# A change to a kernel

A Trainium2 kernel in raw Bass. Each change is traced through the code before it is run; then its result is given, and at the end why.

## The inputs

From the reference program:

~~~python
D_MODEL = 1024
BATCH = 1
SEQ = 256
DEPTH = 1
HEAD_DIM = 64
NSA_HEADS = 8
NSA_KV_HEADS = 2
NSA_GROUP = NSA_HEADS // NSA_KV_HEADS
SB_HEADS = 8
CMP_BLOCK = 32
CMP_STRIDE = 16
CMP_HIDDEN = HEAD_DIM
SEL_BLOCK = 64
SEL_TOPK = 16
WINDOW = 512
NSA_QBLOCK = 64
SB_QBLOCK = 128
N_BUCKETS = 32
MAX_DISTANCE = 128
D_FF = 4 * D_MODEL
EPS = 1e-6
FORCED_BONUS = 1e4
NEG_BLOCK = -1e9
NEG_LOGIT = -1e30
Q_A_W = NSA_HEADS * HEAD_DIM
KV_A_W = NSA_KV_HEADS * HEAD_DIM
GATE_A_W = NSA_HEADS * 3
SB_W = SB_HEADS * HEAD_DIM
IN_SPLITS = (Q_A_W, KV_A_W, KV_A_W, KV_A_W, KV_A_W, KV_A_W, KV_A_W, GATE_A_W, SB_W, SB_W, SB_W, D_MODEL, D_MODEL)
IN_WIDTH = Q_A_W + 6 * KV_A_W + GATE_A_W + 3 * SB_W + 2 * D_MODEL
MEM_LEN = 256
CHUNK = 128
SG_GROUPS = 8
SG_GROUP_DIM = 64
SG_WIDTH = SG_GROUPS * SG_GROUP_DIM
MLA_HEADS = 8
MLA_NOPE = 64
MLA_ROPE = 32
MLA_V = 64
MLA_QK = MLA_NOPE + MLA_ROPE
MLA_Q_RANK = 384
MLA_KV_RANK = 256
MLA_WIDTH = MLA_HEADS * MLA_V
MEM_HEADS = 4
COL_U = 0
def setup_inputs(seed=0):
    out = dict(first_inputs(seed))
    for name, value in second_inputs(seed + 1).items():
        if name != "x":
            out[name + "_2"] = value
    return out
def setup_inputs(seed=0):
    import zlib
    import numpy as np
    out = dict(_drawn_inputs(seed))
    spreads = {}
    factors = {'rel_bias': 3.27,
     'norm1_g': 8.0,
     'norm2_g': 5.325,
     'cmp_k_w1': 3.374,
     'cmp_k_w2': 3.211,
     'q_norm_g': 8.0,
     'k_norm_g': 8.0,
     'ffn1_norm_2': 2.901,
     'mix_norm_2': 2.846,
     'b_gate_2': 21.573,
     'sg_ln_g_2': 39.058,
     'sg_ln_b_2': 64.0,
     'mla_cq_norm_2': 8.0,
     'mla_ckv_norm_2': 8.0,
     'mla_q_norm_2': 8.0,
     'mla_k_norm_2': 8.0,
     'mem_norm_2': 8.0,
     'mem_q_norm_2': 8.0,
     'mem_k_norm_2': 8.0,
     'ffn2_norm_2': 10.623,
     'sg_b_2': 6.536}
    for name, (base, spread) in spreads.items():
        noise = np.random.default_rng([zlib.crc32(name.encode()), seed]).standard_normal(out[name].shape)
        drawn = base * np.exp(spread * noise) if base else spread * noise
        out[name] = __import__('jax').numpy.asarray(drawn.astype(out[name].dtype))
    for name, factor in factors.items():
        out[name] = (out[name] * factor).astype(out[name].dtype)
    return out
~~~

## The kernel

This version passes the check below. Parts that the changes do not touch are left out, as marked.

~~~python
from contextlib import ExitStack
import numpy as np
import concourse.bass as bass
from concourse import mybir
F32 = mybir.dt.float32
F32R = mybir.dt.float32r
I32 = mybir.dt.int32
ACT = mybir.ActivationFunctionType
ALU = mybir.AluOpType
AX = mybir.AxisListType
P = 128
T = 256
TT = T // P
D = 1024
KD = D // P
HD = 64
DFF, DFF2 = 4096, 2816
KF, KF2 = DFF // P, DFF2 // P
NEG = -1e30
EPS = 1e-6
N_CMP = 15
# ... lines 22 to 30 left out
SQ = 3
RING = 6
# ... lines 33 to 41 stand in the diff
PI_2 = 0.0019350051879882812
PI_3 = float(np.float32(TWO_PI - PI_1 - PI_2))
# ... lines 44 to 49 left out
def rot(cols):
    half = len(cols) // 2
# ... lines 52 to 56 left out
def stream_chunks():
# ... lines 58 to 66 left out
    half = [span(k * P) for k in range(4)]
# ... lines 68 to 190 left out
def plan_psum(proj, attn, long):
    where, used = {}, [0] * 8
    for names, banks in ((proj, [0, 1, 2]), (attn, [3, 4, 5, 6]), (long, [7])):
        for n, name in enumerate(names):
# ... lines 195 to 198 left out
    for m, b in enumerate(MIX_BANKS):
        where[f"mix2_{m}"] = (b, used[b])
        used[b] += 1
    return where
# ... lines 203 to 216 stand in the diff
    out += [f"cq{b}" for b in range(3)] + [f"ckv{b}" for b in range(2)] + ["kr"] + [f"qm{b}" for b in range(4)]
    out += ["kr_rot"]
# ... lines 219 to 252 left out
ROW_X, ROW_MEM, ROW_1, ROW_2, ROW_3, ROW_4 = range(6)
def build(nc, stream, ada, x_t, mem_t, cols_d, mats_d, buckets_d, table_d, pos_d, cmp_w2_d,
# ... lines 255 to 257 left out
    with ExitStack() as ctx:
        def sb(name, shape, dt=F32):
            return ctx.enter_context(nc.sbuf_tensor(name, shape, dt))
        def sem(name):
            return ctx.enter_context(nc.semaphore(name))
# ... lines 263 to 269 left out
        def R(ap):
            return bass.AP(rounded_view[ap.tensor.name], ap.offset, ap.ap)
# ... lines 272 to 277 left out
        ada_ring = sb("ada_ring", [P, ADA_RING, D])
        ada_acc = sb_split("ada_acc", [P, 2, D])
        mod = sb("mod", [P, 48])
# ... lines 281 to 287 left out
        u_lo = sb_split("u_lo", [P, KD, T])
# ... lines 289 to 304 left out
        mem_n, mem_squares, mem_n_lo = wide[:, 0:8, :], wide[:, 8:16, :], wide[:, 24:32, :]
# ... lines 306 to 312 left out
        qa = sb("qa", [P, 4, T])
# ... lines 314 to 345 left out
        sg_w = ada_ring[:, 1, :].rearrange("p (g t) -> p g t", t=P)
        sg_ln = ada_ring[:, 2, :].rearrange("p (w f) -> p w f", w=2)
# ... lines 348 to 351 left out
        ada_early = dict(zip(ADA_BY_POOL_QUEUE + ADA_BY_SP_QUEUE, spare))
        c_spread = flat(u[:, 4:8, :]).rearrange("p (k c) -> p k c", c=P)
        sg_stat = sb("sg_stat", [P, TT, 12])
        slot_full = [sem(f"slot_full{i}") for i in range(RING)]
        slot_used, slot_rounded, slot_split = sem("slot_used"), sem("slot_rounded"), sem("slot_split")
        slot_split_by_pool = sem("slot_split_by_pool")
        ada_full = [sem(f"ada_full{i}") for i in range(ADA_RING)]
        ada_early_full = {(j, k): sem(f"ada_early_full{j}{k}") for j in range(2) for k in range(KD)}
        ada_used, scale_summed = sem("ada_used"), sem("scale_summed")
# ... lines 361 to 367 stand in the diff
        c_tanh_ready = sem("c_tanh_ready")
        zeros_ready, lines_ready, sg_w_ready = sem("zeros_ready"), sem("lines_ready"), sem("sg_w_ready")
        squares_ready, k_squares_ready = sem("squares_ready"), sem("k_squares_ready")
        row_squares_ready, row_rinv_ready = sem("row_squares_ready"), sem("row_rinv_ready")
        row_gathering, row_gathered = sem("row_gathering"), sem("row_gathered")
        rinv_ready, normed = sem("rinv_ready"), sem("normed")
        u_normed, u_rounded, u_ready = sem("u_normed"), sem("u_rounded"), sem("u_ready")
        mod_ready, half_bias_ready = sem("mod_ready"), sem("half_bias_ready")
        gate_t_ready, tanh_ready = sem("gate_t_ready"), sem("tanh_ready")
        cmp_tanh_ready, cmp_rinv_ready, cmp_k_ready = sem("cmp_tanh_ready"), sem("cmp_rinv_ready"), sem("cmp_k_ready")
        sb_log_ready, softplus_ready, sb_logits_ready = sem("sb_log_ready"), sem("softplus_ready"), sem("sb_logits_ready")
        logits_ready, weights_raw, weights_ready = sem("logits_ready"), sem("weights_raw"), sem("weights_ready")
        merged_raw, merged_rounded, merged_ready = sem("merged_raw"), sem("merged_rounded"), sem("merged_ready")
        silu_ready = sem("silu_ready")
        hidden_raw, hidden_rounded, hidden_ready = sem("hidden_raw"), sem("hidden_rounded"), sem("hidden_ready")
        latent_ready, k_pe_ready = sem("latent_ready"), sem("k_pe_ready")
        rope_angle_ready, rope_ready = sem("rope_angle_ready"), sem("rope_ready")
        sg_var_ready, sg_dev_ready, sg_ln_ready = sem("sg_var_ready"), sem("sg_dev_ready"), sem("sg_ln_ready")
        sg_ready = sem("sg_ready")
        branches_added = sem("branches_added")
        gelu_ready, raw_gate_ready = sem("gelu_ready"), sem("raw_gate_ready")
        ones_ready = sem("ones_ready")
        act_step, dve_step = sem("act_step"), sem("dve_step")
# ... lines 391 to 407 left out
        def ada_steps_through(j):
            return (j + 1) * KD - ADA_EARLY
# ... lines 410 to 413 left out
        def splitter(split):
            at = {"next": 0}
            def ahead(name, reach=HALVES):
                while at["next"] < len(split_slots) and split_slots[at["next"]] < slot_at[name] + reach:
                    split(at["next"], split_slots[at["next"]])
                    at["next"] += 1
# ... lines 420 to 424 left out
        def mat(name):
            return mats[:, MAT[name], :]
# ... lines 427 to 443 left out
        def _(sp):
            def load(r, i):
                sp.dma_start(ring[:, r * SLOT * P:(r + 1) * SLOT * P], stream[i]).then_inc(slot_full[r], 16)
            def load_ada_early(j, k):
                sp.dma_start(ada_early[j, k], ada[j * KD + k]).then_inc(ada_early_full[j, k], 16)
# ... lines 449 to 459 stand in the diff
            sp.dma_start(mats[:, 2:, :], mats_d[:, 2:, :]).then_inc(loaded["mats"], 16)
            for r in range(4, RING):
                load(r, r)
            sp.dma_start(buckets, buckets_d).then_inc(loaded["bias_in"], 16)
            sp.dma_start(table[:, :], table_d).then_inc(loaded["bias_in"], 16)
            sp.dma_start(cmp_w2, cmp_w2_d).then_inc(loaded["small"], 16)
            for e, rr in enumerate((LO, HI)):
                sp.dma_start(kc_ext.rearrange("p w h t -> p (w h) t")[rr, :, T - e:T - e + 32],
                             cmp_pos_d[rr, :].unsqueeze(1).to_broadcast([HD, 4, 32])).then_inc(loaded["small"], 16)
            sp.dma_start(pos_i[:, :], pos_d).then_inc(loaded["pos"], 16)
            full(sp, "ada0b")
            for half, name in ((slice(0, 4), "mem"), (slice(4, 8), "mem_end")):
                sp.dma_start(mem_n[:, half, :], mem_t[:, half, :]).then_inc(loaded[name], 16)
            rounds = n_slots // RING
            with sp.Fori(1, rounds) as i:
                for r in range(RING):
                    sp.wait_ge(slot_used, i * RING + (r + 1 - RING))
                    load(r, i * RING + r)
            for n in range(rounds * RING, n_slots):
                sp.wait_ge(slot_used, n + 1 - RING)
                load(n % RING, n)
            for m in range(KD):
                evacuated(sp, f"f2d{m}")
                sp.dma_start(out_t[:, m, :], x[:, m, :]).then_inc(stored, 16)
            sp.wait_ge(stored, 16 * KD)
        @block.tensor
        def _(pe):
            at = {"chunk": 0, "owed": 0, "squares": 0}
            def mm(out, lhs, rhs, start=False, stop=False):
                return nc.tensor.matmul(out, lhs, rhs, start=start, stop=stop, skip_group_check=True)
            def claim(name):
                b, k = where[name]
                if k:
                    pe.wait_ge(bank_free[b], k)
                return psum[b]
            def done(ins, name):
                ins.then_inc(bank_full[where[name][0]], 1)
                slot_at[name] = max(at["chunk"] - 1, 0) // SLOT
# ... lines 498 to 531 left out
            def project_first(name, rhs, row):
# ... lines 533 to 536 left out
                for i in range(KD):
                    c = slice(i * P, (i + 1) * P)
                    pe.wait_ge(u_rounded, row * KD + i + 1)
# ... lines 540 to 543 left out
                for i in range(KD):
                    pe.wait_ge(u_ready, row * KD + i + 1)
                    ins = mm(ps[:, 0:T], w_hi[:, i * P:(i + 1) * P], R(lo[:, i, :]), stop=i == KD - 1)
                done(ins, name)
            def project_tokens(names, k, lhs, width, halfway=None, ready=None):
                ps = [claim(n) for n in names]
                hi, lo = lhs
                for i in range(k):
# ... lines 552 to 557 left out
                    for t in range(TT):
# ... lines 559 to 564 left out
                        if i == k - 1:
                            done(ins, names[t])
            def sum_squares(name, matrix, n=1):
                ps = claim("ss_" + name)
                for i in range(n):
                    q = at["squares"]
                    at["squares"] += 1
                    pe.wait_ge(squares_ready, q + 1)
                    ins = mm(ps[:, 0:T], mat(matrix), squares[:, q % SQ, :], i == 0, i == n - 1)
# ... lines 574 to 580 stand in the diff
                    pe.wait_ge(row_squares_ready, row * KD + i + 1)
                    ins = mm(ps[:, 0:T], mat("ones"), row_squares[:, i, :], stop=i == KD - 1)
                done(ins, name)
            def sum_row(name, row, src):
                ps = claim(name)
                for i in range(KD):
                    pe.wait_ge(row_squares_ready, row * KD + i + 1)
                    ins = mm(ps[:, 0:T], mat("ones"), src[:, i, :], i == 0, i == KD - 1)
                done(ins, name)
# ... lines 590 to 593 left out
            def ada_part(j):
                pe.wait_ge(ada_used, ada_steps_through(j))
                name = f"ada{j}"
                done(ada_columns(claim(name), j, 0), name)
            u_parts, hidden_parts, mem_parts = (u, u_lo), (hidden, hidden_lo), (mem_hi, mem_lo)
            def shift_block(k):
                pe.wait_ge(ada_early_full[0, k], 16)
                for half, c in enumerate("ab"):
                    name = f"ada0{c}"
                    ps = bank(name) if k else claim(name)
# ... lines 604 to 619 stand in the diff
            pe.wait_ge(loaded["bias_in"], 32)
            done(mm(claim("bias")[0:8, 0:512], table[:, :], buckets[:, :], True, True), "bias")
            pe.wait_ge(loaded["small"], 48)
            for n in ("kc", "vc", "ks", "kw"):
                project(n, KD, u_parts)
            pe.wait_ge(loaded["mats"], 16)
            sum_squares("ks", "halves")
# ... lines 627 to 640 stand in the diff
            for w, n in enumerate("kv"):
                evacuated(pe, n + "c" if n == "v" else "kc")
                name = f"cmp_hid_{n}"
                ps = claim(name)
                for i in range(CMP_CHUNKS):
                    chunk = at["chunk"]
# ... lines 647 to 680 left out
            def sb_logits(h):
# ... lines 682 to 686 left out
                mm(ps[:, T:T + P], mat("neg_suffix"), soft[:, T:T + P])
                mm(ps[:, 0:P], mat("ident"), mat("not_before"))
                mm(ps[:, T:T + P], mat("ident"), mat("not_before"), stop=True).then_inc(sb_logits_ready, 1)
            def sb_values(h):
                evacuated(pe, f"sbz{h}")
                name = f"sbo{h // 2}"
                ps = claim(name) if h % 2 == 0 else bank(name)
                w = sbw[:, h % 2, 3, :]
                mm(ps[:, 0:T], pair_v[:, 0, h, :], w[:, 0:T], h % 2 == 0)
# ... lines 696 to 702 stand in the diff
                                ("c", slice(P, T), slice(272, 528))):
                    ps = claim(f"nsa{i}{c}")
                    done(mm(ps[:, 0:k.stop - k.start], qa[:, b, q], kcat[:, s, k], True, True), f"nsa{i}{c}")
            def turn_block(ps, at_col, src):
                return nc.tensor.transpose(ps[:, at_col:at_col + P], src, mat("ident"))
            def nsa_turn(i):
                pe.wait_ge(weights_ready, i + 1)
                w = logit[:, 1 - i % 2, :]
                for br, c in enumerate("sw"):
# ... lines 712 to 735 left out
            for h in range(8):
                project(f"ma{h}", KD, u_parts)
                if h == 0:
                    cmp_turn()
                if h == 1:
# ... lines 741 to 748 stand in the diff
                if h == 7:
                    for n in ("vsw0", "vsw1", "ks", "kw", "qa0", "qa1", "qa2", "qa3", "cmp_out_v"):
# ... lines 751 to 756 left out
            nsa_scores(1)
# ... lines 758 to 764 stand in the diff
                if i < 6:
                    nsa_scores(i + 2)
            nsa_values(7)
            for m in range(KD):
                project(f"up_nsa{m}", 4, (attn_a, attn_a_lo1), (lambda i: evacuated(pe, f"nsao{i}")) if m == 0 else None)
                if m % 2:
                    sum_squares(f"mem_k{m // 2}", "ones")
                project(f"up_sb{m}", 4, (attn_b, attn_b_lo1), (lambda i: evacuated(pe, f"sbo{i}")) if m == 0 else None)
                if m == 0:
                    pe.wait_ge(loaded["mem_back"], 32)
# ... lines 775 to 778 left out
            project_tokens(["mem_v0", "mem_v1"], KD, mem_parts, 512, lambda: sum_gathered("x1_ss", ROW_1))
# ... lines 780 to 785 stand in the diff
                project_first(f"{p}g0", u_parts, row)
                sum_gathered(f"x{row - ROW_1 + 1}_ss", row)
# ... lines 788 to 930 left out
            for m in range(MIX_EARLY):
# ... lines 932 to 935 left out
                slot_at[f"mix2_{m}"] = (at["chunk"] - 1) // SLOT
# ... lines 937 to 940 left out
            swiglu("f2", ROW_4, KF + KF2)
        @block.gpsimd
        def _(pool):
            def load_ada(n):
                if n < ADA_EARLY + ADA_RING:
                    full(pool, "ada0b")
                else:
                    pool.wait_ge(ada_used, n - ADA_EARLY - ADA_RING + 1)
                pool.dma_start(ada_ring[:, (n - ADA_EARLY) % ADA_RING, :], ada[n]).then_inc(ada_full[(n - ADA_EARLY) % ADA_RING], 16)
            at = {"q": first_of_pool, "gathered": 0}
            for j, k in ADA_BY_POOL_QUEUE:
# ... lines 952 to 954 left out
            def split_slot(q):
                pool.wait_ge(slot_rounded, q + 1)
                w = slot_weights(split_slots[q])
                pool.tensor_tensor(R(w), w, R(slot_round(q)), ALU.subtract).then_inc(slot_split_by_pool, 1)
# ... lines 959 to 964 left out
            pool.dma_start(bias, bass.AP(bias_rows.tensor, bias_rows.offset, [[1, P], [512, 8], [1, T]])
                           ).then_inc(loaded["bias"], 16)
            pool.memset(bias_cmp[:, :, 0, :], NEG).then_inc(bias_cmp_filled, 1)
            pool.wait_ge(bias_cmp_filled, 1)
# ... lines 969 to 991 stand in the diff
                    q = at["q"]
                    at["q"] += 1
                    if by_pool(q):
                        split_slot(q)
            def gather_squares(row, last):
                for i in range(1, gathered_blocks(row)):
                    split_slots_until(f"{last}{i}")
                    pool.wait_ge(row_squares_ready, row * KD + i + 1)
                    ins = pool.tensor_tensor(row_squares[:, i, :], row_squares[:, i - 1, :], row_squares[:, i, :], ALU.add)
                    if i < gathered_blocks(row) - 1:
                        at["gathered"] += 1
                        ins.then_inc(row_gathering, 1)
# ... lines 1004 to 1012 stand in the diff
            split_slots_until("mb5")
            pool.wait_ge(logits_ready, 8)
# ... lines 1015 to 1020 stand in the diff
                               pattern=[[0, 8], [1, P]], channel_multiplier=-1).then_inc(sg_w_ready, 1)
            for row, last in ((ROW_2, "w2_"), (ROW_3, "f1d"), (ROW_4, "mix2_")):
                gather_squares(row, last)
            split_slots_until("f2d7")
        @block.scalar
        def _(act):
# ... lines 1027 to 1056 left out
            def row_square(dst, src, ready=None):
                for i in range(KD):
                    if ready:
                        ready(i)
                    a(dst[:, i, :], src[:, i, :], ACT.Square).then_inc(row_squares_ready, 1)
            def row_inv(name, reach=HALVES):
                n_row[0] += 1
                output(name, reach)
                free(a(log_ms[:, :], bank(name)[:, 0:T], ACT.Ln, scale=1.0 / D, bias=col("eps")), name)
                evacuated(act, name)
                a(row_rinv[:, :], log_ms[:, :], ACT.Exp, scale=-0.5).then_inc(row_rinv_ready, 1)
                act.wait_ge(row_rinv_ready, n_row[0])
            def round_row(row, hi, lo):
                for i in range(KD):
                    act.wait_ge(u_normed, (row - (row > ROW_2)) * KD + i + 1)
                    a(R(hi[:, i, :]), lo[:, i, :], ACT.Copy).then_inc(u_rounded, 1)
            def shift_row(row, shift, meanwhile=None):
                for i in range(KD):
                    if meanwhile and i in (2, 6):
                        ahead(meanwhile, i // 6)
                    act.wait_ge(u_normed, (row - (row > ROW_2)) * KD + i + 1)
                    a(R(u[:, i, :]), u_lo[:, i, :], ACT.Identity,
                      bias=mod[:, shift * 8 + i:shift * 8 + i + 1]).then_inc(u_rounded, 1)
# ... lines 1080 to 1089 left out
            act.wait_ge(loaded["cols"], 16)
            a(c_act[:, 0, :], cols[:, AT["c"]:AT["c"] + 8], ACT.Tanh, scale=0.5).then_inc(c_tanh_ready, 1)
# ... lines 1092 to 1104 stand in the diff
                output(f"vsw{t}")
                src = bank(f"vsw{t}")[:, 0:256].rearrange("p (r s d) -> p r s d", r=2, d=HD)
# ... lines 1107 to 1111 left out
            for w, n in enumerate(("kc", "vc")):
# ... lines 1113 to 1117 left out
                if w == 0:
                    act.wait_ge(loaded["mem"], 16)
                    act.wait_ge(loaded["mem_end"], 16)
                for i in range(4 * w, 4 * w + 4):
                    a(mem_squares[:, i, :], mem_n[:, i, :], ACT.Square).then_inc(row_squares_ready, 1)
            square("ks")
            square("kw")
            inv_rms("ks", HD, None)
# ... lines 1126 to 1140 stand in the diff
            for w, n in enumerate("kv"):
# ... lines 1142 to 1152 left out
            act.wait_ge(mem_stored, 32)
# ... lines 1154 to 1189 left out
            def nsa_exp(i):
                w = logit[:, 1 - i % 2, :]
                at = [w[:, 0:128], w[:, 128:256], w[:, 256:512], w[:, 512:768], w[:, 768:768 + N_CMP], w[:, 784:784 + N_CMP]]
# ... lines 1193 to 1244 left out
            act.wait_ge(hidden_raw, KF)
            round_hidden(KF - 1)
            def round_and_square(row, last, i, gain, after):
# ... lines 1248 to 1250 left out
                a(R(u[:, i, :]), x[:, i, :], ACT.Copy, scale=col(gain, i)).then_inc(u_rounded, 1)
                if after:
                    ahead(after)
                a(row_squares[:, i, :], x[:, i, :], ACT.Square).then_inc(row_squares_ready, 1)
# ... lines 1255 to 1376 left out
        def _(dve):
# ... lines 1378 to 1380 left out
            def split_slot(q, n):
# ... lines 1382 to 1385 left out
                v.tensor_tensor(R(w), w, R(slot_round(q)), ALU.subtract).then_inc(slot_split, 1)
# ... lines 1387 to 1409 left out
            def norm_row(hi, lo, src, gain, row, shift=None, meanwhile=None):
                dve.wait_ge(row_rinv_ready, row + 1)
                for i in range(KD):
                    v.scalar_tensor_tensor(out=lo[:, i, :], in0=src[:, i, :], scalar=gain[:, i:i + 1], in1=row_rinv[:, :],
                                           op0=ALU.mult, op1=ALU.mult).then_inc(u_normed, 1)
                if meanwhile:
                    meanwhile()
                for i in range(KD):
                    dve.wait_ge(u_rounded, row * KD + i + 1)
                    if shift is None:
                        ins = v.tensor_tensor(R(lo[:, i, :]), lo[:, i, :], R(hi[:, i, :]), ALU.subtract)
                    else:
                        ins = v.scalar_tensor_tensor(out=R(lo[:, i, :]), in0=lo[:, i, :], scalar=shift[:, i:i + 1],
                                                     in1=R(hi[:, i, :]), op0=ALU.add, op1=ALU.subtract)
                    ins.then_inc(u_ready, 1)
            def gains(name):
                return cols[:, AT[name]:AT[name] + KD]
            def ada_step():
                n = n_ada[0]
                n_ada[0] += 1
                j, k = (n + ADA_EARLY) // KD, n % KD
                first = k == 0
                r = n % ADA_RING
                dve.wait_ge(ada_full[r], 16 * (n // ADA_RING + 1))
                w = ada_ring[:, r, :]
                acc = ada_acc[:, j % 2, :]
                c = c_act[:, 1, k:k + 1]
                if first:
                    if j >= 4:
                        output(f"ada{j - 2}")
                    v.tensor_scalar(acc, w, c, None, ALU.mult).then_inc(ada_used, 1)
                else:
                    dve.wait_ge(ada_used, n)
                    v.scalar_tensor_tensor(out=acc, in0=w, scalar=c, in1=acc, op0=ALU.mult, op1=ALU.add).then_inc(ada_used, 1)
            def ada_bias(j):
                return cols[:, AT["ada_b"] + j * 8:AT["ada_b"] + (j + 1) * 8]
            def ada_scale(at, sums, j, gain, name):
# ... lines 1447 to 1449 left out
                v.tensor_tensor(at, at, gains(gain), ALU.mult).then_inc(mod_ready, 1)
            def ada_reduce(j):
                at, name = mod[:, j * 8:(j + 1) * 8], f"ada{j}"
                sums = bank(name)[:, 0:KD]
                if j == 4:
                    ada_scale(at, sums, j, "norm2_g", name)
                else:
                    output(name)
                    free(v.tensor_tensor(at, sums, ada_bias(j), ALU.add), name)
                    taken(name)
                    v.tensor_scalar(at, at, 0.5 if j == 2 else 1.0, None, ALU.mult).then_inc(mod_ready, 1)
            v.memset(mat("ones"), 1.0).then_inc(ones_ready, 1)
            v.memset(half_column[:, :], 0.5).then_inc(ones_ready, 1)
            dve.wait_ge(c_tanh_ready, 1)
            step(v.scalar_tensor_tensor(out=c_act[:, 1, :], in0=c_act[:, 0, :], scalar=1.0, in1=cols[:, AT["c"]:AT["c"] + 8],
                                        op0=ALU.add, op1=ALU.mult))
            v.tensor_scalar(c_spread, c_act[:, 1, :].unsqueeze(2).to_broadcast([P, KD, P]), 0.5, None, ALU.mult).then_inc(c_spread_ready, 1)
            v.tensor_scalar(half_bias[:, :], cols[:, AT["b_gate_2"]:AT["b_gate_2"] + 24], 0.5, None, ALU.mult).then_inc(half_bias_ready, 1)
            for k in range(KD):
                dve.wait_ge(ada_early_full[1, k], 16)
                w, acc, c = ada_early[1, k], ada_acc[:, 1, :], c_act[:, 1, k:k + 1]
                if k == 0:
                    v.tensor_scalar(acc, w, c, None, ALU.mult).then_inc(scale_summed, 1)
# ... lines 1473 to 1479 stand in the diff
                full(dve, name)
                kept = ada_acc[:, 0, half * 512:(half + 1) * 512].rearrange("p (i c) -> p i c", c=P)
                free(v.tensor_tensor(kept, bank(name)[:, :].rearrange("p (i c) -> p i c", c=P),
# ... lines 1483 to 1488 stand in the diff
            free(ins, "ada1")
# ... lines 1490 to 1512 stand in the diff
            for n, off in (("ks", 0), ("kw", P)):
# ... lines 1514 to 1516 left out
                for s, rr in enumerate((LO, HI)):
                    for first, dst in ((0, off), (P, late)):
                        ins = v.scalar_tensor_tensor(out=kcat[rr, s, dst:dst + P], in0=bank(n)[rr, first:first + P],
                                                     scalar=col("k_slc_norm" if n == "ks" else "k_win_norm", 0, rr),
# ... lines 1521 to 1541 stand in the diff
                ahead(f"sbz{h}")
                dve.wait_ge(sb_log_ready, h + 1)
                w = sbw[:, h % 2, :, :]
                step(v.scalar_tensor_tensor(out=w[:, 2, :], in0=bank(f"sbz{h}")[:, 0:384], scalar=0.0, in1=w[:, 1, :],
                                            op0=ALU.max, op1=ALU.add))
# ... lines 1547 to 1549 left out
            for h in range(8):
# ... lines 1551 to 1566 left out
                if h == 2:
                    ahead("ss_cmp")
                    dve.wait_ge(cmp_rinv_ready, 1)
                    for s, rr in enumerate((LO, HI)):
                        ins = v.scalar_tensor_tensor(out=kcat[rr, s, T:T + N_CMP], in0=cmp_k[rr, 0, 0:N_CMP],
                                                     scalar=col("k_cmp_norm", 0, rr), in1=cmp_k[rr, 3, 0:N_CMP],
                                                     op0=ALU.mult, op1=ALU.mult)
# ... lines 1574 to 1585 stand in the diff
                if i >= 2:
                    output(f"nsat{i - 2}c")
                early = w[:, 0:256].rearrange("p (r k) -> p r k", r=2)
                late = w[:, 256:768].rearrange("p (r k) -> p r k", r=2)
                def add(out, ps, b):
                    return v.scalar_tensor_tensor(out=out, in0=ps, scalar=HD ** -0.5, in1=b, op0=ALU.mult, op1=ALU.add)
# ... lines 1592 to 1621 left out
            dve.wait_ge(loaded["bias"], 16)
            dve.wait_ge(lines_ready, 2)
            dve.wait_ge(mem_stored, 32)
            nsa_logits(0)
            split_output(attn_b[:, 3, :], attn_b_lo1[:, 3, :], "sbo3")
# ... lines 1627 to 1633 stand in the diff
                if i and i % 2 == 0:
                    split_output(attn_a[:, i // 2 - 1, :], attn_a_lo1[:, i // 2 - 1, :], f"nsao{i // 2 - 1}")
# ... lines 1636 to 1640 left out
            def rest_of_merged(n, m, lo):
                dve.wait_ge(merged_rounded, n + 1)
                v.tensor_tensor(R(lo[:, m, :]), lo[:, m, :], R(merged[:, m, :]), ALU.subtract).then_inc(merged_ready, 1)
            def rest_of_hidden(n, i):
                dve.wait_ge(hidden_rounded, n + 1)
                v.tensor_tensor(R(hidden_lo[:, i, :]), hidden_lo[:, i, :], R(hidden[:, i, :]), ALU.subtract).then_inc(hidden_ready, 1)
            for m in range(KD):
# ... lines 1648 to 1655 left out
                v.tensor_tensor(merged_lo1[:, m, :], merged_lo1[:, m, :], part[:, m % 2, :], ALU.add).then_inc(merged_raw, 1)
# ... lines 1657 to 1662 left out
            def add_residual(name, m, gate, half=0, reach=True):
                if reach:
                    ahead(name)
# ... lines 1666 to 1672 stand in the diff
                taken(f"mix{i}")
            ahead("mem_v0", 1)
            norm_row(u, u_lo, x, mod[:, 32:40], ROW_1, mod[:, 24:32], lambda: ahead("mem_v0", 3))
            def rope_steps():
                dve.wait_ge(loaded["pos"], 16)
# ... lines 1678 to 1689 left out
                for r in range(4):
                    step(v.tensor_scalar(rope[:, r, :], rope[:, r, :], col("phase", r), None, ALU.add))
# ... lines 1692 to 1694 left out
                step(v.tensor_tensor(rope[:, :, :], rope[:, :, :], rope_n, ALU.add))
                yield
                v.tensor_scalar(rope[:, :, :], rope[:, :, :], PI_LIMIT, -PI_LIMIT, ALU.min, ALU.max).then_inc(rope_angle_ready, 1)
# ... lines 1698 to 1709 stand in the diff
                    v.scalar_tensor_tensor(out=R(u_lo[:, i, :]), in0=x[:, i, :], scalar=gain[:, i:i + 1], in1=R(u[:, i, :]),
                                           op0=ALU.mult, op1=ALU.subtract).then_inc(u_ready, 1)
# ... lines 1712 to 1722 left out
            def swiglu(p, row, before):
                dve.wait_ge(row_rinv_ready, row + 1)
                for m in range(KF2):
# ... lines 1726 to 1732 left out
                    dve.wait_ge(silu_ready, before - KF + m + 1)
# ... lines 1734 to 1743 left out
            for first, n, last, sums, meanwhile in ((0, 3, "cq2", "ss_cq", "ckv1"), (3, 2, "ckv1", "ss_ckv", "qm0")):
# ... lines 1745 to 1747 left out
                for i in range(first, first + n):
# ... lines 1749 to 1752 left out
                    v.tensor_tensor(R(lo), lo, R(z), ALU.subtract).then_inc(latent_ready, 1)
# ... lines 1754 to 1761 left out
            v.tensor_tensor(kr[:, 1, :], kr[:, 1, :], part[:, 0, :], ALU.add).then_inc(k_pe_ready, 1)
# ... lines 1763 to 1795 left out
            def sg_norm():
                ahead("su3")
                dve.wait_ge(sg_dev_ready, 1)
                dve.wait_ge(loaded["sg"], 48)
                for t in range(TT):
# ... lines 1801 to 1803 left out
                    v.tensor_tensor(s, s, sg_ln[:, 1, :], ALU.add).then_inc(sg_ln_ready, 1)
# ... lines 1805 to 1845 left out
            def spatial_output(b, c):
# ... lines 1847 to 1854 left out
                if c == TT - 1:
                    taken(name)
                    step(v.tensor_copy(R(attn_a[:, b, :]), attn_a_lo2[:, b, :]))
                    v.tensor_tensor(R(attn_a_lo2[:, b, :]), attn_a_lo2[:, b, :], R(attn_a[:, b, :]), ALU.subtract).then_inc(sg_ready, 1)
            def add_branch(m):
                taken(f"br_b{m}")
                v.tensor_tensor(merged_lo2[:, m, :], merged_lo2[:, m, :], part[:, m % 2, :], ALU.add).then_inc(branches_added, 1)
# ... lines 1862 to 1889 left out
            for m in range(KD):
                gate_branch(part[:, m % 2, :], 2 * KD + m, f"br_c{m}", False)
                evacuated(dve, f"br_c{m}")
                v.tensor_tensor(merged_lo2[:, m, :], merged_lo2[:, m, :], part[:, m % 2, :], ALU.add).then_inc(merged_raw, 1)
# ... lines 1894 to 1960 left out
~~~

## The check

Each version is built for the chip and then run in the instruction-level simulator with its race detector on. The run must end, and the outputs must be finite and agree with the reference within bounds. A version can fail by a data race, a semaphore race, a deadlock, NaN or inf, wrong values, a read of memory that it has not written, or a refusal by the build. The simulator fills memory that was never written with NaN and refuses most reads of bytes that still belong to an earlier tile.

## Change 1, to the kernel above

~~~diff
--- before.py
+++ after.py
@@ -33,9 +33,9 @@
 HALVES = 4
 ADA_RING = 3
 ADA_EARLY = 16
-ADA_BEFORE_MEM, ADA_OVER_MEM = 21, 29
-ADA_BY_POOL_QUEUE = ((0, 0), (1, 0), (1, 1), (0, 2), (0, 3), (1, 5), (0, 4), (0, 5), (0, 7))
-ADA_BY_SP_QUEUE = ((0, 1), (1, 2), (1, 3), (1, 4), (1, 6), (1, 7), (0, 6))
+ADA_BEFORE_STORE, ADA_LATE = 28, 40
+ADA_BY_POOL_QUEUE = ((1, 0), (1, 1), (1, 3), (1, 4), (1, 5), (0, 3), (1, 6), (0, 6), (0, 7))
+ADA_BY_SP_QUEUE = ((1, 2), (0, 0), (0, 1), (0, 2), (0, 4), (0, 5), (1, 7))
 BIG = 12582912.0
 TWO_PI = 6.283185307179586
 PI_1 = 6.28125
@@ -203,14 +203,15 @@
 def proj_names():
     out = ["x_ss"]
     out += ["vsw0", "vsw1", "vsb0", "vsb1", "ga", "bias", "kc", "vc", "ks", "kw"]
-    out += [f"qa{b}" for b in range(4)] + ["kb0", "kb1", "mem_ss", "kb2", "kb3"] + [f"qb{b}" for b in range(4)]
-    out += ["ada2", "cmp_hid_k", "cmp_hid_v", "ada3", "ma0", "cmp_turn_k", "cmp_turn_v"]
-    out += ["ga_turn", "ma1", "cmp_out_k", "cmp_out_v", "ma2", "ma3", "ma4", "ma5", "ada4", "ma6", "ma7"]
-    out += ["mb0", "ada5"] + [f"mb{b}" for b in range(1, 8)]
+    out += [f"qa{b}" for b in range(4)] + ["mem_ss"] + [f"kb{b}" for b in range(4)] + [f"qb{b}" for b in range(4)]
+    out += ["ada2", "cmp_hid_k", "cmp_hid_v", "ma0", "cmp_turn_k", "cmp_turn_v"]
+    out += ["ga_turn", "ma1", "cmp_out_k", "cmp_out_v", "ma2", "ada3", "ma3", "ma4", "ma5", "ma6", "ma7"]
+    out += ["mb0", "ada4"] + [f"mb{b}" for b in range(1, 8)]
     for m in range(KD):
         out += [f"up_nsa{m}", f"up_sb{m}"]
     out += [f"mix{m}" for m in range(KD)]
-    out += [f"w1_{m}" for m in range(KF)] + [f"w2_{m}" for m in range(KD)]
+    out += [f"w1_{m}" for m in range(10)] + ["ada5"] + [f"w1_{m}" for m in range(10, KF)]
+    out += [f"w2_{m}" for m in range(KD)]
     def swiglu(p):
         return [f"{p}{w}{m}" for m in range(KF2) for w in "gu"] + [f"{p}d{m}" for m in range(KD)]
     out += swiglu("f1")
@@ -361,7 +362,7 @@
         bank_full = [sem(f"bank_full{b}") for b in range(8)]
         bank_free = [sem(f"bank_free{b}") for b in range(8)]
         loaded = {n: sem(f"loaded_{n}") for n in ("x", "x_end", "mem", "mem_end", "mem_back", "cols", "mats", "bias_in", "small", "pos", "sg", "bias")}
-        mem_stored = sem("mem_stored")
+        mem_stored, mem_summed = sem("mem_stored"), sem("mem_summed")
         c_spread_ready, shift_ready, ident_loaded = sem("c_spread_ready"), sem("shift_ready"), sem("ident_loaded")
         bias_stored, bias_cmp_filled = sem("bias_stored"), sem("bias_cmp_filled")
         stored = sem("stored")
@@ -449,11 +450,11 @@
             sp.dma_start(cols[:, :], cols_d).then_inc(loaded["cols"], 16)
             for half, name in ((slice(0, 4), "x"), (slice(4, 8), "x_end")):
                 sp.dma_start(x[:, half, :], x_t[:, half, :]).then_inc(loaded[name], 16)
-            for part_and_chunk in ADA_BY_SP_QUEUE[:4]:
+            for part_and_chunk in ADA_BY_SP_QUEUE[:5]:
                 load_ada_early(*part_and_chunk)
             sp.dma_start(mats[:, MAT["ident"], :], mats_d[:, MAT["ident"], :]).then_inc(ident_loaded, 16)
             load(0, 0)
-            for part_and_chunk in ADA_BY_SP_QUEUE[4:]:
+            for part_and_chunk in ADA_BY_SP_QUEUE[5:]:
                 load_ada_early(*part_and_chunk)
             for r in range(1, 4):
                 load(r, r)
@@ -574,7 +575,7 @@
                 done(ins, "ss_" + name)
             def sum_gathered(name, row):
                 ps = claim(name)
-                pe.wait_ge(row_gathered, row - ROW_1 + 2)
+                pe.wait_ge(row_gathered, row - ROW_1 + 1)
                 n = gathered_blocks(row)
                 mm(ps[:, 0:T], mat("ones"), row_squares[:, n - 1, :], True)
                 for i in range(n, KD):
@@ -604,16 +605,13 @@
                     ins = mm(ps[:, :], c_spread[:, k, :], ada_early[0, k][:, half * 512:(half + 1) * 512], k == 0, k == KD - 1)
                     if k == KD - 1:
                         done(ins, name)
-            pe.wait_ge(c_spread_ready, 1)
-            shift_block(0)
             pe.wait_ge(ones_ready, 2)
             sum_row("x_ss", ROW_X, merged)
-            for k in range(1, 5):
+            pe.wait_ge(c_spread_ready, 1)
+            for k in range(KD):
                 shift_block(k)
             pe.wait_ge(scale_summed, KD)
             done(ada_columns(claim("ada1"), 1, 0), "ada1")
-            for k in range(5, KD):
-                shift_block(k)
             project_tokens(["vsw0", "vsw1"], KD, u_parts, 256, ready=lambda i: pe.wait_ge(u_ready, ROW_X * KD + i + 1))
             project_tokens(["vsb0", "vsb1"], KD, u_parts, 512)
             project("ga", KD, u_parts)
@@ -627,14 +625,13 @@
             for b in range(4):
                 project(f"qa{b}", KD, u_parts)
                 sum_squares(f"qa{b - 1}" if b else "kw", "halves")
+            ps = claim("mem_ss")
+            pe.wait_ge(mem_summed, 3)
+            done(mm(ps[:, 0:T], mat("ones"), mem_squares[:, 0, :], True, True), "mem_ss")
             for b in range(4):
                 project(f"kb{b}", KD, u_parts)
                 if b == 0:
                     sum_squares("qa3", "halves")
-                if b == 1:
-                    ps = claim("mem_ss")
-                    pe.wait_ge(row_gathered, 1)
-                    done(mm(ps[:, 0:T], mat("ones"), mem_squares[:, 0, :], True, True), "mem_ss")
             for b in range(4):
                 project(f"qb{b}", KD, u_parts)
             ada_part(2)
@@ -696,7 +693,6 @@
                 ins = mm(ps[:, P:T], pair_v[:, 1, h, :], w[:, T:T + P], stop=h % 2 == 1)
                 if h % 2 == 1:
                     done(ins, name)
-            ada_part(3)
             def nsa_scores(i):
                 b, s = i // 2, i % 2
                 for c, q, k in (("a", slice(0, P), slice(0, 272)), ("b", slice(P, T), slice(0, 272)),
@@ -741,8 +737,7 @@
                     cmp_out()
                 if h == 2:
                     cmp_sum()
-                if h == 5:
-                    ada_part(4)
+                    ada_part(3)
                 if h < 7:
                     sb_scores(h + 1)
                 sb_logits(h)
@@ -758,7 +753,7 @@
             for i in range(8):
                 project(f"mb{i}", KD, u_parts)
                 if i == 0:
-                    ada_part(5)
+                    ada_part(4)
                 if i:
                     nsa_values(i - 1)
                 nsa_turn(i)
@@ -780,6 +775,8 @@
             project_first("w1_0", u_parts, ROW_1)
             for m in range(1, KF):
                 project(f"w1_{m}", KD, u_parts)
+                if m == 9:
+                    ada_part(5)
             for m in range(KD):
                 project(f"w2_{m}", KF, hidden_parts, (lambda i: pe.wait_ge(hidden_ready, i + 1)) if m == 0 else None)
             def swiglu(p, row, before):
@@ -969,23 +966,13 @@
             pool.wait_ge(loaded["bias"], 16)
             for t, seen in enumerate((P // CMP_STRIDE - 1, N_CMP)):
                 pool.tensor_copy(bias_cmp[:, :, t, 0:seen], backwards(bias, (seen - 1) * CMP_STRIDE, seen, CMP_STRIDE)).then_inc(lines_ready, 1)
-            for n in range(ADA_EARLY + ADA_RING, ADA_BEFORE_MEM):
-                load_ada(n)
-            pool.wait_ge(row_squares_ready, (ROW_MEM + 1) * KD)
-            for n in (4, 2, 1):
-                ins = pool.tensor_tensor(mem_squares[:, 0:n, :], mem_squares[:, 0:n, :], mem_squares[:, n:2 * n, :], ALU.add)
-                if n > 1:
-                    at["gathered"] += 1
-                    ins.then_inc(row_gathering, 1)
-                    pool.wait_ge(row_gathering, at["gathered"])
-            ins.then_inc(row_gathered, 1)
-            for n in range(ADA_BEFORE_MEM, ADA_OVER_MEM):
+            for n in range(ADA_EARLY + ADA_RING, ADA_BEFORE_STORE):
                 load_ada(n)
             pool.wait_ge(u_rounded, (ROW_MEM + 1) * KD)
             pool.dma_start(mem_parts_kept[0], R(mem_n)).then_inc(mem_stored, 16)
             pool.wait_ge(u_ready, (ROW_MEM + 1) * KD)
             pool.dma_start(mem_parts_kept[1], R(mem_n_lo)).then_inc(mem_stored, 16)
-            for n in range(ADA_OVER_MEM, 48):
+            for n in range(ADA_BEFORE_STORE, ADA_LATE + ADA_RING):
                 load_ada(n)
             def split_slots_until(name):
                 while at["q"] < len(split_slots) and split_slots[at["q"]] < slot_at[name] + HALVES:
@@ -1004,9 +991,6 @@
                         pool.wait_ge(row_gathering, at["gathered"])
                 ins.then_inc(row_gathered, 1)
             split_slots_until("mb0")
-            pool.wait_ge(ada_used, ada_steps_through(5))
-            pool.dma_start(sg_w[:, :, :], sg_w_d).then_inc(loaded["sg"], 16)
-            pool.dma_start(sg_ln[:, :, :], sg_ln_d).then_inc(loaded["sg"], 16)
             evacuated(pool, "sbz7")
             pool.wait_ge(mem_stored, 32)
             pool.dma_start(R(mem_hi), mem_parts_kept[0]).then_inc(loaded["mem_back"], 16)
@@ -1015,6 +999,11 @@
             pool.dma_start(R(mem_lo), mem_parts_kept[1]).then_inc(loaded["mem_back"], 16)
             gather_squares(ROW_1, "mix")
             split_slots_until("mem_v1")
+            for n in range(ADA_LATE + ADA_RING, 48):
+                load_ada(n)
+            pool.wait_ge(ada_used, ada_steps_through(5))
+            pool.dma_start(sg_w[:, :, :], sg_w_d).then_inc(loaded["sg"], 16)
+            pool.dma_start(sg_ln[:, :, :], sg_ln_d).then_inc(loaded["sg"], 16)
             pool.dma_start(sg_b, sg_b_d).then_inc(loaded["sg"], 16)
             pool.wait_ge(loaded["sg"], 48)
             pool.affine_select(out=sg_w[:, :, :], in_=sg_w[:, :, :], compare_op=ALU.is_ge, fill=0.0, base=0,
@@ -1092,13 +1081,11 @@
             nc.scalar.preload_act_table_set("natural_log_exp_and_others")
             act.wait_ge(loaded["x"], 16)
             row_square(merged, x, lambda i: act.wait_ge(loaded["x_end"], 16) if i == KD // 2 else None)
-            ahead("x_ss", 1)
-            row_inv("x_ss", 1)
+            row_inv("x_ss", 0)
             ahead("x_ss", HALVES)
+            act.wait_ge(shift_ready, 2)
             for i in range(KD):
                 act.wait_ge(u_normed, ROW_X * KD + i + 1)
-                if i % 4 == 0:
-                    act.wait_ge(shift_ready, i // 4 + 1)
                 a(R(u[:, i, :]), u_lo[:, i, :], ACT.Identity, bias=mod[:, i:i + 1]).then_inc(u_rounded, 1)
             act.wait_ge(zeros_ready, 4)
             for t in range(TT):
@@ -1126,15 +1113,14 @@
             for b in range(4):
                 square(f"qa{b}")
                 inv_rms(f"qa{b - 1}" if b else "kw", HD, (lambda: taken((None, "ks", "kw", "qa0")[b])) if b else None)
+            act.wait_ge(u_normed, (ROW_X + 1) * KD)
+            row_inv("mem_ss")
             inv_rms("qa3", HD, lambda: taken("qa1"))
             for b in range(4):
                 output(f"kb{b}")
                 ps = bank(f"kb{b}")
                 a(pair_k[LO, 2 * b, :], ps[LO, 0:T], ACT.Copy)
                 free(a(pair_k[HI, 2 * b + 1, :], ps[HI, 0:T], ACT.Copy), f"kb{b}")
-                if b == 1:
-                    act.wait_ge(u_normed, (ROW_X + 1) * KD)
-                    row_inv("mem_ss")
             round_row(ROW_MEM, mem_n, mem_n_lo)
             for b in range(4):
                 copy(pair_q[:, b, :], f"qb{b}", scale=HD ** -0.5)
@@ -1473,7 +1459,8 @@
                 else:
                     dve.wait_ge(scale_summed, k)
                     v.scalar_tensor_tensor(out=acc, in0=w, scalar=c, in1=acc, op0=ALU.mult, op1=ALU.add).then_inc(scale_summed, 1)
-            ahead("x_ss", 1)
+                if k == KD - 2:
+                    ahead("x_ss", 1)
             dve.wait_ge(ident_loaded, 16)
             def shift_diagonal(half):
                 name = f"ada0{'ab'[half]}"
@@ -1483,6 +1470,10 @@
                                      mat("ident").unsqueeze(1).to_broadcast([P, 4, P]), ALU.mult), name)
                 evacuated(dve, name)
                 step(v.tensor_reduce(out=mod[:, 4 * half:4 * half + 4], in_=kept, axis=AX.X, op=ALU.add))
+            for half in range(2):
+                shift_diagonal(half)
+                at = slice(4 * half, 4 * half + 4)
+                v.tensor_tensor(mod[:, at], mod[:, at], ada_bias(0)[:, at], ALU.add).then_inc(shift_ready, 1)
             scale = mod[:, 8:16]
             full(dve, "ada1")
             ins = v.scalar_tensor_tensor(out=scale, in0=bank("ada1")[:, 0:KD], scalar=1.0, in1=ada_bias(1), op0=ALU.add, op1=ALU.add)
@@ -1490,23 +1481,19 @@
             evacuated(dve, "ada1")
             step(v.tensor_tensor(scale, scale, gains("norm1_g"), ALU.mult))
             dve.wait_ge(row_rinv_ready, ROW_X + 1)
+            dve.wait_ge(shift_ready, 2)
+            def first_low_part(i):
+                dve.wait_ge(u_rounded, ROW_X * KD + i + 1)
+                v.scalar_tensor_tensor(out=R(u_lo[:, i, :]), in0=u_lo[:, i, :], scalar=mod[:, i:i + 1], in1=R(u[:, i, :]),
+                                       op0=ALU.add, op1=ALU.subtract).then_inc(u_ready, 1)
             for i in range(KD):
                 v.scalar_tensor_tensor(out=u_lo[:, i, :], in0=x[:, i, :], scalar=mod[:, 8 + i:9 + i], in1=row_rinv[:, :],
                                        op0=ALU.mult, op1=ALU.mult).then_inc(u_normed, 1)
-            def shift_half(half):
-                shift_diagonal(half)
-                at = slice(4 * half, 4 * half + 4)
-                v.tensor_tensor(mod[:, at], mod[:, at], ada_bias(0)[:, at], ALU.add).then_inc(shift_ready, 1)
-                dve.wait_ge(shift_ready, half + 1)
-            shift_half(0)
-            for i in range(KD):
-                if i == 2:
-                    shift_half(1)
+                if i:
+                    first_low_part(i - 1)
                 if i == 4:
                     ahead("x_ss", 2)
-                dve.wait_ge(u_rounded, ROW_X * KD + i + 1)
-                v.scalar_tensor_tensor(out=R(u_lo[:, i, :]), in0=u_lo[:, i, :], scalar=mod[:, i:i + 1], in1=R(u[:, i, :]),
-                                       op0=ALU.add, op1=ALU.subtract).then_inc(u_ready, 1)
+            first_low_part(KD - 1)
             output("bias")
             free(v.tensor_copy(bias_line, bank("bias")[0:8, :]), "bias")
             dve.wait_ge(zeros_ready, 4)
@@ -1521,21 +1508,25 @@
                                                      in1=r[rr, first:first + P], op0=ALU.mult, op1=ALU.mult)
                 free(ins, n)
                 ada_step()
+            dve.wait_ge(row_squares_ready, (ROW_MEM + 1) * KD)
+            for i, n in enumerate((4, 2, 1)):
+                v.tensor_tensor(mem_squares[:, 0:n, :], mem_squares[:, 0:n, :], mem_squares[:, n:2 * n, :], ALU.add).then_inc(mem_summed, 1)
+                dve.wait_ge(mem_summed, i + 1)
             for b in range(4):
                 normalise(f"qa{b}", [qa[:, b, :]], "q_norm")
                 ada_step()
-            for b in range(4):
+            for b in range(2):
                 ahead(f"kb{b}")
                 ada_step()
-            norm_row(mem_n, mem_n_lo, mem_n, gains("mem_norm_2"), ROW_MEM, None, lambda: ahead("qb0"))
+            def between_the_parts():
+                ahead("kb3")
+                ada_step()
+            norm_row(mem_n, mem_n_lo, mem_n, gains("mem_norm_2"), ROW_MEM, None, between_the_parts)
             for b in range(3):
                 ahead(f"qb{b}")
                 ada_step()
             ada_reduce(2)
             for _ in range(3):
-                ada_step()
-            ada_reduce(3)
-            for _ in range(2):
                 ada_step()
             before = mat("before")
             def softplus(h):
@@ -1574,12 +1565,12 @@
                     ins.then_inc(cmp_k_ready, 1)
                 if h < 7:
                     softplus(h + 1)
-                for _ in range(2 if h < 6 else 1):
+                for _ in range(2 if h == 6 else 1):
                     ada_step()
                 if h and h % 2 == 0:
                     split_output(attn_b[:, h // 2 - 1, :], attn_b_lo1[:, h // 2 - 1, :], f"sbo{h // 2 - 1}")
-                if h == 5:
-                    ada_reduce(4)
+                if h == 4:
+                    ada_reduce(3)
             def nsa_logits(i):
                 h = i // 2 + 4 * (i % 2)
                 w, st = logit[:, 1 - i % 2, :], stats[:, i % 2, :, :]
@@ -1627,7 +1618,7 @@
             nsa_logits(1)
             dve.wait_ge(gate_t_ready, TT)
             nsa_scale(0)
-            ada_reduce(5)
+            ada_reduce(4)
             for i in range(8):
                 output(f"nsat{i}w")
                 free(v.tensor_copy(turned[:, i % 2, 1, 0:384], bank(f"nsat{i}w")[:, 0:384]), f"nsat{i}w")
@@ -1666,7 +1657,7 @@
                 full(dve, name)
                 free(v.scalar_tensor_tensor(out=x[:, m, :], in0=bank(name)[:, half * T:(half + 1) * T], scalar=gate, in1=x[:, m, :],
                                             op0=ALU.mult, op1=ALU.add), name)
-            dve.wait_ge(mod_ready, 4)
+            dve.wait_ge(mod_ready, 3)
             for m in range(KD):
                 add_residual(f"mix{m}", m, mod[:, 16 + m:17 + m])
             for i in range(KD):
@@ -1698,12 +1689,18 @@
                 yield
             steps = rope_steps()
             for m in range(KF):
+                if m < KD:
+                    ada_step()
                 taken(f"w1_{m}")
                 v.tensor_tensor(hidden_lo[:, m, :], part[:, m % 2, :], part[:, m % 2, :], ALU.mult).then_inc(hidden_raw, 1)
                 if m:
                     rest_of_hidden(m - 1, m - 1)
-                next(steps, None)
+                if m == 11:
+                    ada_reduce(5)
+                if m > 11:
+                    next(steps, None)
             rest_of_hidden(KF - 1, KF - 1)
+            dve.wait_ge(mod_ready, 4)
             def add_and_split(last, gate, gain, row, reach_later=False):
                 def low_part(i):
                     dve.wait_ge(u_rounded, row * KD + i + 1)
~~~

### Trace

1. Hunks in order.
 - Constants: 28 and 40 replace 21 and 29; pairs move between the two early-load tuples, and both are reordered.
 - `proj_names`: `mem_ss` moves before `kb0`, `ada3` after `ma2`, `ada4` after `mb0`, `ada5` after `w1_9`.
 - New semaphore `mem_summed`.
 - SP: five early loads precede the identity load.
 - PE: `row_gathered` target drops by one; all shift blocks precede `ada1`; `mem_ss`, `ada_part(3)`, `(4)` and `(5)` move.
 - Pool: the mem sum goes away; ring loads split at 28 and 43; the `sg_w` and `sg_ln` loads move after `mem_v1`.
 - ACT: both shift halves are awaited first; `row_inv("mem_ss")` moves.
 - DVE: shift diagonals come before the scale; the mem sum is added; ada steps and reductions are redistributed; the `mod_ready` waits become 3, then 4.

2. Early tuples. Part 0 holds chunks 3,6,7 (Pool) and 0,1,2,4,5 (SP). Part 1 holds 0,1,3,4,5,6 (Pool) and 2,7 (SP). That is sixteen distinct pairs, nine and seven as before, so `zip` with `spare` stays whole and every `ada_early_full[j, k]` gets one increment of 16. SP slices `[:5]` and `[5:]` cover seven.

3. DVE steps. ks and kw give 2, qa gives 6, two kb give 8, `between_the_parts` 9, three qb 12, `ada_reduce(2)`, three more 15. The head loop gives one each and two at h=6, so 24. The w1 loop adds eight: 32, which is 48 − 16. PE's targets are 8, 16, 24 and 32 for parts 2 to 5, and each reduction follows its count: 12, 20, 24, 32.

4. Ring loads. `load_ada(n)` waits for `ada_used` of n − 18. Loads 19 to 27 need 1 to 9. Step index 8 (n=24) needs load 24, which waits for 6. Pool then waits for the mem row's `u_rounded` and `u_ready`; DVE reaches both with steps up to index 8, already loaded. Loads 28 to 42 wait for 10 to 24; the 24th step uses n=39, whose load waits for 21. Loads 43 to 47 wait for 25 to 29, and step m=3 of w1 uses n=43, released by step m=0. No ring cycle arises.

5. Does Pool stall too long while PE needs its splits? The first stall, on `ada_used` 24, ends at DVE h=7, which needs PE through its h=6 round. The second sits after `split_slots_until("mem_v1")`: `pool.wait_ge(ada_used, ada_steps_through(5))` needs 32, hence step m=7, which follows `taken("w1_6")`. PE's w1 slots beyond the reach of `mem_v1` plus HALVES would, where `by_pool(q)` holds, wait for Pool. That would be a cycle PE → Pool → DVE → PE. `by_pool`, `first_of_pool` and `SLOT` are left out, so whether such a slot lies before `w1_6` is not shown. This stays a real risk, not a finding.

6. The accumulators. Index 16 starts part 4 in `ada_acc` 0 at h=1 after `output("ada2")`; part 2 was reduced earlier. Index 24 starts part 5 in buffer 1 after `output("ada3")`, reduced at h=4. The shift's `kept` uses buffer 0 before index 0, in order on DVE, with `step` on the reduction that consumes it.

7. PSUM rotation. `ada3` precedes `ma3`, `ma4`, `ma5`; with three projection banks `ma5` needs it freed. PE issues `sb_scores(5)` and `sb_logits(4)` before `ma5`, so DVE can finish h=4 and `ada_reduce(3)`. `ada5` precedes `w1_10` and `w1_11`; DVE takes `w1_11`, then reduces, and only `w1_12` needs that bank. `ada4` takes the place that `ada5` had. Claim order matches the list each time.

8. mem sum. ACT raises `row_squares_ready` to 16 before `square("ks")`, and DVE waits for `(ROW_MEM + 1) * KD` = 16. The adds use n=4, 2, 1; each increments `mem_summed` and is awaited, so no same-engine read-after-write is left open, the hazard that the Trainium skill's VectorE page warns of. Output and first input coincide exactly, so no shifted overlap occurs. PE waits for 3 before reading block 0. PE has by then issued `qa3`, whose bank needs only the normalisation of `qa0`, after the sum. ACT's `row_inv` then follows `inv_rms("qa2")`, and the `u_normed` 8 wait still protects `row_rinv`.

9. `row_gathered`. With the mem increment gone, ROW_1 to ROW_4 raise it to 1, 2, 3, 4, and PE's `row - ROW_1 + 1` matches. `row_gathering` is still counted by `at["gathered"]`.

10. Shift and `c_spread`. `c_spread` lies over `u[:, 4:8, :]`. ACT writes `u` only after `shift_ready` 2, which follows `full` on `ada0b`, so PE has finished reading `c_spread`. DVE waits for `shift_ready` 2, and `first_low_part(i)` waits for `u_rounded` i+1. ACT needs only `u_normed` i+1, issued before `first_low_part(i)`, so the interleaving advances.

11. Does `full(..., "ada0b")` still cover every reuse of early storage? Formerly blocks 5 to 7 followed `pe.wait_ge(scale_summed, KD)`, so `ada0b` implied that DVE had read part 1. Now the wait comes after all shift blocks, and the implication is lost. SP's mem load into `mem_n` and Pool's first ring loads are gated by `ada0b`. If a part-1 chunk lies in those bytes, the DMA can overwrite it unordered. The definition of `spare` is left out, so that overlap is not established. It is the second open risk.

12. `mod_ready`. Parts 2, 3 and 4 give 3. The mix residual uses columns 16 to 23 and ROW_1 uses 24 to 39, all covered. The wait for 4 comes after `ada_reduce(5)` and before `add_and_split`. The rope generator starts at m=12, leaving twenty calls; its total number of yields is partly hidden.

13. `sg_w` and `sg_ln` overlay ring rows 1 and 2. Pool waits for `ada_used` 32, so all ring reads have completed, and the third `sg` load brings the count to 48 before `affine_select`.

14. Weighing. Every visible count, claim order and hand-off agrees. The riskiest new accesses are the early-storage reuse of step 11 and the Pool stall of step 5; each turns on an unprinted definition, and the printed lines show no overlap and no Pool-owned slot in the stalled stretch. If the version failed, a deadlock in w1 or an early data race would be the likely form. The riskiest access closed by a printed line is PE's read of the summed squares, closed by `pe.wait_ge(mem_summed, 3)`. The forecast is a pass, with moderate confidence.

Verdict before the run: it passes the check (chance of passing: 60 in 100).

### Result

The version failed with a data race.

~~~text
RaceCondition: Single-core race (core 0)
WRITE(ada_ring) without proper synchronization with prior op READ(ada_ring) which is DVE instruction #6, but this WRITE is only synchronized with DVE instructions through #4. The current op is SDMA packets on SWDGE queue 0 (qPoolDynamic) engines 0,1,2,3,4,5,6,7,8,9,10,11,12,13,14,15 (#9 on engine 0).
Prior Instruction I-11872 : DVE TensorScalarPtr wait:S[ada_early_full10]>=16 out=[dt.float32@ada_acc_set+1024:[[2048, 128], [1, 1024]]] in=[dt.float32@ada_ring_set:[[3072, 128], [1, 1024]], dt.float32@c_act_set+8:[[16, 128], [1, 1]]] op0=AluOpType.mult reverse0=False op1=AluOpType.bypass reverse1=False apply_transpose=False is_tensor_scalar_addr=False is_scalar_tensor_tensor=False is_tensor_tensor_scan=False negate_second_output=False  update:S[scale_summed]++1
Current Instruction I-9479 :  PL DMACopy wait:S[bank_full5]>=1 out=[dt.float32@ada_ring_set:[[3072, 128], [1, 1024]]] in=[dt.float32@in_ada_set+2097152:[[1024, 128], [1, 1024]]] queue=qPoolDynamic mode=Copy oob_is_err=True cce_op=AluOpType.bypass single_packet=False ant_dge_precooked=False  update:S[ada_full0]+=16
~~~

## Trying a fix

Step 11 found this. Pool's load 16 (offset 2097152 = 16 · 128 · 1024) waits for `bank_full5`, while DVE #6 reads part 1 chunk 0. Restoring `scale_summed` before the last shift block orders every `ada0b` waiter after DVE's reads, SP's mem loads included, which a wait in `load_ada` alone would not.

~~~diff
--- before.py
+++ after.py
@@ -609,7 +609,8 @@
             sum_row("x_ss", ROW_X, merged)
             pe.wait_ge(c_spread_ready, 1)
-            for k in range(KD):
+            for k in range(KD - 1):
                 shift_block(k)
             pe.wait_ge(scale_summed, KD)
+            shift_block(KD - 1)
             done(ada_columns(claim("ada1"), 1, 0), "ada1")
             project_tokens(["vsw0", "vsw1"], KD, u_parts, 256, ready=lambda i: pe.wait_ge(u_ready, ROW_X * KD + i + 1))
~~~

The eighth block signals `ada0b`, so its increment now follows DVE's eight reads of part 1. DVE's scale loop never waits for `ada0b`, and PE issues `x_ss` earlier, so no cycle is added there. Bank and step counts stay. The risk is what the race hid: Pool's wait for 32 steps in w1, which step 5 left open. It could still deadlock, so confidence is moderate. Chance of passing: 66 in 100.

The patched version passed the check.

The run confirms that PE's wait before the last shift block closes the race, and the check reported no second fault; the patched version was not run on a chip. The patch cures the fault and keeps all shift blocks ahead of `ada1`. It gives up the last block's overlap with DVE's scale sums. Waiting for `scale_summed` both in `load_ada` and before SP's mem loads would also order these two waiters after DVE's reads. Whether early chunks lie under `mem_n` is not shown.

## Why change 1 failed

The rule is the code's own: before a ring row is rewritten, the wait must cover every reader of the early chunk kept there. A PE increment vouches for DVE's reads only if it is ordered after them, as it once was through PE's wait for `scale_summed`. A chip has the same missing order: the skill pages say engines synchronise only through semaphores and call unsynced access a real hazard.

The trace in hindsight. Step 11 found the lost implication and then set it aside: the overlap "is not established". Step 14 named it as an open risk and still forecast a pass. Its sentence that every visible hand-off agrees was false: step 11 had just shown that `ada0b` no longer implies DVE's reads of part 1.

The printed code gave strong evidence, though `spare` itself is left out. Of the ring loads only the first three wait for `ada0b`, the end of PE's reading of early chunks; that guard has no evident purpose unless ring rows hold such chunks. The change also put (1, 0), (1, 1), (1, 3) at the head of `ADA_BY_POOL_QUEUE`, whose places are zipped first with `spare`, and DVE is the reader of part 1. Step 2 checked the tuples as sets and never asked which reader each place now has.

Step 5's suspected Pool stall did not show: the patched version keeps those lines and ran to the end. The step counts in 3, 4, 6 and 12 recount correctly.

To carry over. When a wait is moved past an increment that other queues use as permission to overwrite storage, list every engine that reads that storage and check that the increment, or another wait ahead of the overwrite, still follows all of their reads. A guard on a buffer's first loads is itself evidence that something else lives there.
